# Gated linear unit: first half times sigmoid of second half

A Trainium2 kernel in Tile, and a series of changes to it. Each change is traced through the code, then its result is given.

The 8192 rows are cut into 32 tiles of 128 partitions by two rows, held in two input slots `xs` and two output slots `os`. The sync queue loads a tile, the scalar engine applies the sigmoid in place to the second half of each row, the vector engine multiplies the halves into `os`, and the scalar queue stores the result; the last tile is stored in fourths on the sync queue. Ordering across engines and DMAs is by hand-written semaphores: `loaded` holds a tile's first sigmoid, `ready` (one per tile's first sigmoid plus 16 per store before the last tile) or `sigmoid` holds each multiply, and `product` holds stores and the reload of a slot. The first load is moved into the entry block, and `close` clears the semaphores after the counted work.

## The reference

~~~python
import numpy as np
def setup_inputs():
    return {
        "x": np.random.randn(8192, 8192).astype(np.float32),
    }
def reference(x: np.ndarray) -> np.ndarray:
    a, b = np.split(x, 2, axis=-1)
    return a * (1 / (1 + np.exp(-b)))
import numpy as _np_drawn
_drawn = setup_inputs
def setup_inputs():
    _np_drawn.random.seed(32211537)
    return _drawn()
~~~

## The kernel

This version passes the check below.

~~~python
from contextlib import ExitStack
import concourse.bass as bass
import concourse.tile as tile
from concourse import mybir
from concourse._compat import with_exitstack
P = 128
R = 2
SLOTS = 2
class _Program:
    def __init__(self, nc, x, out):
        self.nc = nc
        fp32 = mybir.dt.float32
        n_rows, n_cols = x.shape
        self.half = n_cols // 2
        self.n_tiles = n_rows // (P * R)
        self.x = x.rearrange("(n p r) m -> n p (r m)", p=P, r=R)
        self.out = out.rearrange("(n p r) m -> n p (r m)", p=P, r=R)
        self.xs = [nc.alloc_sbuf_tensor(f"x_sb{s}", [P, R * n_cols], fp32).ap() for s in range(SLOTS)]
        self.os = [nc.alloc_sbuf_tensor(f"o_sb{s}", [P, R * self.half], fp32).ap() for s in range(SLOTS)]
        self.loaded = [nc.alloc_semaphore(f"loaded{s}") for s in range(SLOTS)]
        self.ready = [nc.alloc_semaphore(f"ready{s}") for s in range(SLOTS)]
        self.product = nc.alloc_semaphore("product")
        self.sigmoid = nc.alloc_semaphore("sigmoid")
        self.arrived = nc.alloc_semaphore("arrived")
        self.last = nc.alloc_semaphore("last")
        self.to_ready = [0] * SLOTS
        self.products = self.sigmoids = self.lasts = 0
        self.done = {}
    def load(self, i, after=None):
        s = i % SLOTS
        ins = self.nc.sync.dma_start(out=self.xs[s][:, :], in_=self.x[i]).then_inc(self.loaded[s], 16)
        if i >= SLOTS:
            ins._wait_ge(self.product, self.done[i - SLOTS])
        return ins
    def work(self, i, pieces):
        nc, s = self.nc, i % SLOTS
        rows = self.xs[s].rearrange("p (r h m) -> p r h m", r=R, h=2)
        packed = self.os[s].rearrange("p (r m) -> p r m", r=R)
        waits = []
        for k, (r, c) in enumerate(pieces):
            b = rows[:, r, 1, c]
            sig = nc.scalar.activation(out=b, in_=b, func=mybir.ActivationFunctionType.Sigmoid)
            if k == 0:
                sig._wait_ge(self.loaded[s], 16 * (i // SLOTS + 1))
                self.to_ready[s] += 1 + (16 if i >= SLOTS else 0)
                waits.append((self.ready[s], self.to_ready[s]))
                sig.then_inc(self.ready[s], 1)
            else:
                self.sigmoids += 1
                waits.append((self.sigmoid, self.sigmoids))
                sig.then_inc(self.sigmoid, 1)
        for (r, c), wait in zip(pieces, waits):
            mul = nc.vector.tensor_mul(out=packed[:, r, c], in0=rows[:, r, 0, c], in1=rows[:, r, 1, c])
            mul._wait_ge(*wait)
            mul.then_inc(self.product, 1)
            self.products += 1
        self.done[i] = self.products
    def store(self, i, lo=0, hi=None, products=None):
        s, final = i % SLOTS, i == self.n_tiles - 1
        hi = R * self.half if hi is None else hi
        queue = self.nc.sync if final else self.nc.scalar
        ins = queue.dma_start(out=self.out[i][:, lo:hi], in_=self.os[s][:, lo:hi])
        ins._wait_ge(self.product, self.done[i] if products is None else products)
        if final:
            self.lasts += 16
            ins.then_inc(self.last, 16)
        else:
            ins.then_inc(self.ready[s], 16)
        return ins
    def trace(self):
        n, half = self.n_tiles, self.half
        whole = [(slice(0, R), slice(0, half))]
        fourths = [(slice(r, r + 1), slice(h * half // 2, (h + 1) * half // 2)) for r in range(R) for h in range(2)]
        self.load(1)
        for i in range(n):
            self.work(i, fourths if i in (0, n - 1) else whole)
            if i + SLOTS < n:
                self.load(i + SLOTS)
            if i < n - 1:
                self.store(i)
        for k in range(4):
            self.store(n - 1, k * half // 2, (k + 1) * half // 2, self.products - 3 + k)
    def close(self):
        nc, s = self.nc, (self.n_tiles - 2) % SLOTS
        for engine in (nc.scalar, nc.vector, nc.sync):
            engine.drain().then_inc(self.arrived, 1)
        nc.gpsimd.wait_ge(self.arrived, 3)
        nc.gpsimd.wait_ge(self.ready[s], self.to_ready[s] + 16)
        ids = sorted(h.num for h in (*self.loaded, *self.ready, self.product, self.sigmoid, self.arrived))
        assert ids == list(range(ids[0], ids[-1] + 1)) and self.last.num not in ids
        nc.gpsimd.sem_clear(range(ids[0], ids[-1] + 1))
        nc.gpsimd.drain()
        nc.sync.wait_ge(self.last, self.lasts).then_inc(self.last, -self.lasts)
def _launch_early(nc):
    SP = mybir.EngineType.SP
    entry, body = (b.instructions for b in nc.main_func.blocks[:2])
    load = next(i for i in body if i.engine == SP and i.opcode == "DMACopy")
    assert not load.sync_info.on_wait
    body.remove(load)
    where = next(k for k, i in enumerate(entry) if i.engine == SP and i.opcode == "Drain")
    entry.insert(where, load)
@with_exitstack
def kernel_body(
    ctx: ExitStack,
    tc: tile.TileContext,
    x: bass.AP,
    out: bass.AP,
):
    nc = tc.nc
    prog = _Program(nc, x, out)
    tc.info.no_tile_sem_insts.add(prog.load(0).ins.name)
    tc.close()
    tc.compile()
    _launch_early(nc)
    prog.trace()
    prog.close()
_INS = ['x']
_OUTS = [((8192, 4096), 'float32')]
def kernel(**inputs):
    import numpy as _np
    import concourse.bacc as _bacc
    import concourse.tile as _tile
    from concourse import mybir as _mybir
    from concourse.bass_utils import run_bass_kernel_spmd as _run
    nc = _bacc.Bacc("TRN2", target_bir_lowering=False, num_devices=1)
    arrays, args = {}, []
    for name in _INS:
        a = _np.ascontiguousarray(inputs[name])
        if a.dtype.kind in "iu":
            a = a.astype(_np.int64)
        arrays[f"in_{name}_dram"] = a
        args.append(nc.dram_tensor(f"in_{name}_dram", a.shape, _mybir.dt.from_np(a.dtype), kind="ExternalInput").ap())
    for i, (shape, dtype) in enumerate(_OUTS):
        dt = _mybir.dt.from_np(_np.dtype(dtype))
        args.append(nc.dram_tensor(f"out_{i}_dram", shape, dt, kind="ExternalOutput").ap())
    with _tile.TileContext(nc) as tc:
        kernel_body(tc, *args)
    r = _run(nc, [arrays], core_ids=[0])
    got = tuple(r.results[0][f"out_{i}_dram"] for i in range(len(_OUTS)))
    return got[0]
~~~

## The check

Each version is built for the chip and then run in the instruction-level simulator with its race detector on. The run must end, and the outputs must be finite and agree with the reference within bounds. A version can fail by a data race (a PSUM bank conflict among them), a semaphore race, a deadlock, NaN or inf, wrong values, a read of memory that it has not written, or a refusal by the build. The simulator fills memory that was never written with NaN and refuses most reads of bytes that still belong to an earlier tile. Tile gives a tile its slot at its first write; tiles of one tag take their slots in the order in which the code first writes them, while other ready work may be reordered; a deadlock over slots is found when the kernel is built.

## Change 1, to the kernel above

~~~diff
--- before.py
+++ after.py
@@ -21,14 +21,17 @@
         self.ready = [nc.alloc_semaphore(f"ready{s}") for s in range(SLOTS)]
         self.product = nc.alloc_semaphore("product")
         self.sigmoid = nc.alloc_semaphore("sigmoid")
+        self.row = nc.alloc_semaphore("row")
         self.arrived = nc.alloc_semaphore("arrived")
         self.last = nc.alloc_semaphore("last")
-        self.to_ready = [0] * SLOTS
+        self.to_ready, self.stored = [0] * SLOTS, [0] * SLOTS
         self.products = self.sigmoids = self.lasts = 0
         self.done = {}
-    def load(self, i, after=None):
+    def load(self, i, rows=slice(0, R), landed=None):
         s = i % SLOTS
-        ins = self.nc.sync.dma_start(out=self.xs[s][:, :], in_=self.x[i]).then_inc(self.loaded[s], 16)
+        part = slice(rows.start * 2 * self.half, rows.stop * 2 * self.half)
+        ins = self.nc.sync.dma_start(out=self.xs[s][:, part], in_=self.x[i][:, part])
+        ins.then_inc(landed or self.loaded[s], 16)
         if i >= SLOTS:
             ins._wait_ge(self.product, self.done[i - SLOTS])
         return ins
@@ -38,14 +41,19 @@
         packed = self.os[s].rearrange("p (r m) -> p r m", r=R)
         waits = []
         for k, (r, c) in enumerate(pieces):
+            if i == 0 and c.start == 0:
+                self.nudge(r)
             b = rows[:, r, 1, c]
             sig = nc.scalar.activation(out=b, in_=b, func=mybir.ActivationFunctionType.Sigmoid)
             if k == 0:
                 sig._wait_ge(self.loaded[s], 16 * (i // SLOTS + 1))
-                self.to_ready[s] += 1 + (16 if i >= SLOTS else 0)
+                self.to_ready[s] += 1 + self.stored[s]
                 waits.append((self.ready[s], self.to_ready[s]))
                 sig.then_inc(self.ready[s], 1)
+                self.stored[s] = 0
             else:
+                if i == 0 and r.start == 1 and c.start == 0:
+                    sig._wait_ge(self.row, 16)
                 self.sigmoids += 1
                 waits.append((self.sigmoid, self.sigmoids))
                 sig.then_inc(self.sigmoid, 1)
@@ -55,6 +63,12 @@
             mul.then_inc(self.product, 1)
             self.products += 1
         self.done[i] = self.products
+    def nudge(self, r):
+        lo = r.start * 2 * self.half
+        src, dst = self.xs[0][0:16, lo : lo + 8], self.out[1][0:16, lo // 2 : lo // 2 + 8]
+        ins = self.nc.scalar.dma_start(out=dst, in_=src).then_inc(self.ready[1], 16)
+        ins._wait_ge(self.row if r.start else self.loaded[0], 16)
+        self.stored[1] += 16
     def store(self, i, lo=0, hi=None, products=None):
         s, final = i % SLOTS, i == self.n_tiles - 1
         hi = R * self.half if hi is None else hi
@@ -65,15 +79,19 @@
             self.lasts += 16
             ins.then_inc(self.last, 16)
         else:
+            self.stored[s] += 16
             ins.then_inc(self.ready[s], 16)
         return ins
     def trace(self):
         n, half = self.n_tiles, self.half
         whole = [(slice(0, R), slice(0, half))]
+        cuts = (0, half // 4, half // 2, half)
+        by_row = [(slice(0, 1), slice(0, half))] + [(slice(1, 2), slice(a, b)) for a, b in zip(cuts, cuts[1:])]
         fourths = [(slice(r, r + 1), slice(h * half // 2, (h + 1) * half // 2)) for r in range(R) for h in range(2)]
+        self.load(0, slice(1, 2), self.row)
         self.load(1)
         for i in range(n):
-            self.work(i, fourths if i in (0, n - 1) else whole)
+            self.work(i, fourths if i == n - 1 else whole if i else by_row)
             if i + SLOTS < n:
                 self.load(i + SLOTS)
             if i < n - 1:
@@ -85,8 +103,8 @@
         for engine in (nc.scalar, nc.vector, nc.sync):
             engine.drain().then_inc(self.arrived, 1)
         nc.gpsimd.wait_ge(self.arrived, 3)
-        nc.gpsimd.wait_ge(self.ready[s], self.to_ready[s] + 16)
-        ids = sorted(h.num for h in (*self.loaded, *self.ready, self.product, self.sigmoid, self.arrived))
+        nc.gpsimd.wait_ge(self.ready[s], self.to_ready[s] + self.stored[s])
+        ids = sorted(h.num for h in (*self.loaded, *self.ready, self.product, self.sigmoid, self.row, self.arrived))
         assert ids == list(range(ids[0], ids[-1] + 1)) and self.last.num not in ids
         nc.gpsimd.sem_clear(range(ids[0], ids[-1] + 1))
         nc.gpsimd.drain()
@@ -108,7 +126,7 @@
 ):
     nc = tc.nc
     prog = _Program(nc, x, out)
-    tc.info.no_tile_sem_insts.add(prog.load(0).ins.name)
+    tc.info.no_tile_sem_insts.add(prog.load(0, slice(0, 1)).ins.name)
     tc.close()
     tc.compile()
     _launch_early(nc)
~~~

The change loads tile 0 as two row DMAs, recuts its work by row, and adds two small `nudge` DMAs from `xs[0]` into `out[1]`, counted on `ready[1]` through `stored`. Two things are to be checked: whether `load(2)` overwrites `xs[0]` only after both `nudge` reads of it are complete, and whether `store(1)` writes `out[1]` only after both `nudge` writes have landed.

`nudge` reads `self.xs[0][0:16, lo : lo + 8]` with `lo` 0 and 8192, the first elements of each row, and signals only through `.then_inc(self.ready[1], 16)`. `load(2)` rewrites all of `xs[0]` and waits on `product` for `done[0]`. `by_row` has four pieces, so `done[0]` is 4, and only the four multiplies of tile 0 supply those increments. Each multiply waits on a sigmoid, through `ready[0]` or `sigmoid`. A sigmoid that follows `nudge` in the scalar stream shows that the DMA was issued, not that it has read its bytes. `product` can stand at 4 with both reads outstanding, and `load(2)` then writes the bytes they read.

For `out[1]`, both calls run inside `work(0)` and raise `stored[1]` to 32. `work(1)` sets `to_ready[1]` to 33, which takes both DMAs and the sigmoid. `store(1)` waits for `product` at 5, the increment of that multiply, so this write is ordered.

`store(1)` covers all of `out[1]`, so a chip's output would be unharmed whichever bytes `nudge` read. The unordered read and write of `xs[0]` remain a data race under the check.

Verdict: it fails with a data race.

Result: the version failed with a data race.

~~~text
RaceCondition: Single-core race (core 0)
WRITE(x_sb0) without proper synchronization with prior op READ(x_sb0) that updates ready1 to 16, but this WRITE only waited on ready1 >= 0. Both are SDMA packets (numbered per (queue, engine) ring, over the whole run, in the order their producers registered them): prior is packets on HWDGE queue of Activation (qActDynamicHW) engines 0,1,2,3,4,5,6,7,8,9,10,11,12,13,14,15 (#0 on engine 0); current is packets on HWDGE queue of SP (qSPDynamicHW) engines 0,1,2,3,4,5,6,7,8,9,10,11,12,13,14,15 (#3 on engine 0): different DMA queues, and nothing but a waited semaphore orders packets across queues. Rem [cut]
[cut]
~~~

## Change 2, to the kernel above

This one passes the check and is taken as given; a later change starts from it.

~~~diff
--- before.py
+++ after.py
@@ -55,6 +55,12 @@
             mul.then_inc(self.product, 1)
             self.products += 1
         self.done[i] = self.products
+    def nudge(self, r):
+        lo = r.start * 2 * self.half
+        src, dst = self.xs[0][0:16, lo : lo + 8], self.out[0][0:16, lo // 2 : lo // 2 + 8]
+        ins = self.nc.scalar.dma_start(out=dst, in_=src).then_inc(self.product, 16)
+        ins._wait_ge(self.row if r.start else self.loaded[0], 16)
+        self.products += 16
     def store(self, i, lo=0, hi=None, products=None):
         s, final = i % SLOTS, i == self.n_tiles - 1
         hi = R * self.half if hi is None else hi
~~~

## Change 3, on top of change 2

~~~diff
--- before.py
+++ after.py
@@ -21,14 +21,17 @@
         self.ready = [nc.alloc_semaphore(f"ready{s}") for s in range(SLOTS)]
         self.product = nc.alloc_semaphore("product")
         self.sigmoid = nc.alloc_semaphore("sigmoid")
+        self.row = nc.alloc_semaphore("row")
         self.arrived = nc.alloc_semaphore("arrived")
         self.last = nc.alloc_semaphore("last")
-        self.to_ready = [0] * SLOTS
+        self.to_ready, self.stored = [0] * SLOTS, [0] * SLOTS
         self.products = self.sigmoids = self.lasts = 0
         self.done = {}
-    def load(self, i, after=None):
+    def load(self, i, rows=slice(0, R), landed=None):
         s = i % SLOTS
-        ins = self.nc.sync.dma_start(out=self.xs[s][:, :], in_=self.x[i]).then_inc(self.loaded[s], 16)
+        part = slice(rows.start * 2 * self.half, rows.stop * 2 * self.half)
+        ins = self.nc.sync.dma_start(out=self.xs[s][:, part], in_=self.x[i][:, part])
+        ins.then_inc(landed or self.loaded[s], 16)
         if i >= SLOTS:
             ins._wait_ge(self.product, self.done[i - SLOTS])
         return ins
@@ -38,14 +41,19 @@
         packed = self.os[s].rearrange("p (r m) -> p r m", r=R)
         waits = []
         for k, (r, c) in enumerate(pieces):
+            if i == 0 and c.start == 0:
+                self.nudge(r)
             b = rows[:, r, 1, c]
             sig = nc.scalar.activation(out=b, in_=b, func=mybir.ActivationFunctionType.Sigmoid)
             if k == 0:
                 sig._wait_ge(self.loaded[s], 16 * (i // SLOTS + 1))
-                self.to_ready[s] += 1 + (16 if i >= SLOTS else 0)
+                self.to_ready[s] += 1 + self.stored[s]
                 waits.append((self.ready[s], self.to_ready[s]))
                 sig.then_inc(self.ready[s], 1)
+                self.stored[s] = 0
             else:
+                if i == 0 and r.start == 1 and c.start == 0:
+                    sig._wait_ge(self.row, 16)
                 self.sigmoids += 1
                 waits.append((self.sigmoid, self.sigmoids))
                 sig.then_inc(self.sigmoid, 1)
@@ -71,15 +79,19 @@
             self.lasts += 16
             ins.then_inc(self.last, 16)
         else:
+            self.stored[s] += 16
             ins.then_inc(self.ready[s], 16)
         return ins
     def trace(self):
         n, half = self.n_tiles, self.half
         whole = [(slice(0, R), slice(0, half))]
+        cuts = (0, half // 4, half // 2, half)
+        by_row = [(slice(0, 1), slice(0, half))] + [(slice(1, 2), slice(a, b)) for a, b in zip(cuts, cuts[1:])]
         fourths = [(slice(r, r + 1), slice(h * half // 2, (h + 1) * half // 2)) for r in range(R) for h in range(2)]
+        self.load(0, slice(1, 2), self.row)
         self.load(1)
         for i in range(n):
-            self.work(i, fourths if i in (0, n - 1) else whole)
+            self.work(i, fourths if i == n - 1 else whole if i else by_row)
             if i + SLOTS < n:
                 self.load(i + SLOTS)
             if i < n - 1:
@@ -91,8 +103,8 @@
         for engine in (nc.scalar, nc.vector, nc.sync):
             engine.drain().then_inc(self.arrived, 1)
         nc.gpsimd.wait_ge(self.arrived, 3)
-        nc.gpsimd.wait_ge(self.ready[s], self.to_ready[s] + 16)
-        ids = sorted(h.num for h in (*self.loaded, *self.ready, self.product, self.sigmoid, self.arrived))
+        nc.gpsimd.wait_ge(self.ready[s], self.to_ready[s] + self.stored[s])
+        ids = sorted(h.num for h in (*self.loaded, *self.ready, self.product, self.sigmoid, self.row, self.arrived))
         assert ids == list(range(ids[0], ids[-1] + 1)) and self.last.num not in ids
         nc.gpsimd.sem_clear(range(ids[0], ids[-1] + 1))
         nc.gpsimd.drain()
@@ -114,7 +126,7 @@
 ):
     nc = tc.nc
     prog = _Program(nc, x, out)
-    tc.info.no_tile_sem_insts.add(prog.load(0).ins.name)
+    tc.info.no_tile_sem_insts.add(prog.load(0, slice(0, 1)).ins.name)
     tc.close()
     tc.compile()
     _launch_early(nc)
~~~

The change loads tile 0 as two row DMAs, recuts its work by row, calls `nudge` before each row, and counts stores through `stored`. Two things are to be checked: whether `product` reaching `done[0]` means both `nudge` DMAs and all four multiplies of tile 0 are complete, and whether row 1 of `xs[0]` is read only after `row` reaches 16.

`by_row` gives `work(0)` four pieces, and `i == 0 and c.start == 0` is true for pieces 0 and 1. The two `nudge` calls add 32 to `products` and the multiplies add 4, so `done[0]` is 36. The next increment of `product` is tile 1's multiply, which needs tile 1's sigmoid. That sigmoid stands behind `store(0)` on the scalar engine, and `store(0)` itself waits for 36. The Trainium skill's page "DMA: Bandwidth & Descriptors" says that a DMA's semaphore wait is held by the issuing sequencer before dispatch. So 36 takes both DMAs and all four multiplies, and only then do `load(2)` overwrite `xs[0]` and `store(0)` overwrite `out[0]`.

Row 1 occupies columns 8192 to 16383, disjoint from the row 0 DMA. `nudge` for it waits on `row` at 16, its first sigmoid has `sig._wait_ge(self.row, 16)`, the next two follow on the same in-order engine, and its multiplies wait for `sigmoid` at 1, 2 and 3. `nudge` reads the first half of a row, which no sigmoid writes.

For `ready[0]`, `close` awaits 256 + 16 = 272, which 16 sigmoids and 16 stores supply.

Verdict: it passes the check.

Result: the version passed the check.

## Change 4, on top of change 3

~~~diff
--- before.py
+++ after.py
@@ -17,6 +17,7 @@
         self.out = out.rearrange("(n p r) m -> n p (r m)", p=P, r=R)
         self.xs = [nc.alloc_sbuf_tensor(f"x_sb{s}", [P, R * n_cols], fp32).ap() for s in range(SLOTS)]
         self.os = [nc.alloc_sbuf_tensor(f"o_sb{s}", [P, R * self.half], fp32).ap() for s in range(SLOTS)]
+        self.zeros = nc.alloc_sbuf_tensor("zeros", [16, 8], fp32).ap()
         self.loaded = [nc.alloc_semaphore(f"loaded{s}") for s in range(SLOTS)]
         self.ready = [nc.alloc_semaphore(f"ready{s}") for s in range(SLOTS)]
         self.product = nc.alloc_semaphore("product")
@@ -47,13 +48,10 @@
             sig = nc.scalar.activation(out=b, in_=b, func=mybir.ActivationFunctionType.Sigmoid)
             if k == 0:
                 sig._wait_ge(self.loaded[s], 16 * (i // SLOTS + 1))
-                self.to_ready[s] += 1 + self.stored[s]
+                self.to_ready[s] += 1 + (16 if i >= SLOTS else 0)
                 waits.append((self.ready[s], self.to_ready[s]))
                 sig.then_inc(self.ready[s], 1)
-                self.stored[s] = 0
             else:
-                if i == 0 and r.start == 1 and c.start == 0:
-                    sig._wait_ge(self.row, 16)
                 self.sigmoids += 1
                 waits.append((self.sigmoid, self.sigmoids))
                 sig.then_inc(self.sigmoid, 1)
@@ -64,11 +62,11 @@
             self.products += 1
         self.done[i] = self.products
     def nudge(self, r):
-        lo = r.start * 2 * self.half
-        src, dst = self.xs[0][0:16, lo : lo + 8], self.out[0][0:16, lo // 2 : lo // 2 + 8]
-        ins = self.nc.scalar.dma_start(out=dst, in_=src).then_inc(self.product, 16)
-        ins._wait_ge(self.row if r.start else self.loaded[0], 16)
-        self.products += 16
+        lo = r.start * self.half
+        ins = self.nc.scalar.dma_start(out=self.out[1][0:16, lo : lo + 8], in_=self.zeros)
+        ins.then_inc(self.ready[1], 16)
+        ins._wait_ge(*((self.row, 16) if r.start else (self.loaded[0], 17)))
+        self.stored[1] += 16
     def store(self, i, lo=0, hi=None, products=None):
         s, final = i % SLOTS, i == self.n_tiles - 1
         hi = R * self.half if hi is None else hi
@@ -89,6 +87,7 @@
         by_row = [(slice(0, 1), slice(0, half))] + [(slice(1, 2), slice(a, b)) for a, b in zip(cuts, cuts[1:])]
         fourths = [(slice(r, r + 1), slice(h * half // 2, (h + 1) * half // 2)) for r in range(R) for h in range(2)]
         self.load(0, slice(1, 2), self.row)
+        self.nc.gpsimd.memset(self.zeros, 0.0).then_inc(self.loaded[0], 1)
         self.load(1)
         for i in range(n):
             self.work(i, fourths if i == n - 1 else whole if i else by_row)
~~~

The change makes `nudge` copy a memset `zeros` buffer to `out[1]` and count on `ready[1]`, restores the fixed `to_ready` step, and drops the sigmoid's `row` wait. Two things are to be checked: whether `ready[0]` can reach the `to_ready[s] + self.stored[s]` awaited in `close`, and whether `store(1)` is ordered after both `nudge` writes to `out[1]`.

In `close`, `s` is 0. Sixteen tiles use that slot, so `to_ready[0]` ends at 16 + 15 * 16 = 256. `store` still runs `self.stored[s] += 16` for sixteen stores and nothing resets it, so the awaited sum is 512. Sixteen sigmoids and sixteen stores bring `ready[0]` to 272 only. This wait cannot be met, but it stands at the end of the program.

`store(1)` waits for `product` at `done[1]`, which is 5: four multiplies of tile 0 and one of tile 1. The multiply of tile 1 waits on `ready[1]` for `to_ready[1]`, and `1 + (16 if i >= SLOTS else 0)` makes that 1. Both `nudge` DMAs add 16 to the same semaphore during `work(0)`, and tile 1's sigmoid adds 1, for a total of 33. A wait for 1 is therefore met by the first `nudge` alone as well as by the sigmoid.

The multiply may then read `xs[1]` before its sigmoid has run, and `store(1)` may follow while a `nudge` write to `out[1]` is outstanding. This ambiguous wait comes at tile 1, long before `close`.

Verdict: it fails with a semaphore race.

Result: the version failed with a semaphore race.

~~~text
SemaphoreRace: DVE (I-100) waits for semaphore $103 ready1 >= 1, which can be met by Activation (I-87) (incremented it to 16) and also by Activation (I-99) (incremented it to 33): on hardware the wait may pass after either.
~~~

## Change 5, on top of change 3

~~~diff
--- before.py
+++ after.py
@@ -126,7 +126,7 @@
 ):
     nc = tc.nc
     prog = _Program(nc, x, out)
-    tc.info.no_tile_sem_insts.add(prog.load(0, slice(0, 1)).ins.name)
+    tc.info.no_tile_sem_insts.add(prog.load(0).ins.name)
     tc.close()
     tc.compile()
     _launch_early(nc)
~~~

The change makes the early-launched load of tile 0 cover both rows of `xs[0]`, while the separate row 1 load counted on `row` stays. Two things are to be checked: whether the two DMAs that write row 1 of `xs[0]` are ordered or disjoint, and whether every access to row 1 by `nudge`, sigmoid and multiply follows the landing of both.

`prog.load(0)` takes the default `rows=slice(0, R)`, so its `part` is columns 0 to 16383 of `xs[0]`, counted on `loaded[0]`. `trace` still runs `self.load(0, slice(1, 2), self.row)`, which writes columns 8192 to 16383 of the same buffer. `load` adds a wait only for `i >= SLOTS`, so the second DMA has none, and nothing on the sync engine waits for `loaded[0]` between them. The Trainium skill's page "DMA: Bandwidth & Descriptors" says that two DMAs on one queue are not ordered in their writes; only a wait on the first one's completion semaphore orders them. The two writes of row 1 overlap and are unordered.

On the reading side, the first sigmoid waits for `loaded[0]` at 16, and `nudge` for row 1, later in the same scalar stream, waits for `row` at 16. Row 1's sigmoids follow both waits, and its multiplies wait on those sigmoids. The readers are therefore covered.

Both DMAs copy the same bytes of `x[0]` into the same place, so a chip would hold the right values. The check still counts two unordered writes of `x_sb0` as a data race.

Verdict: it fails with a data race.

Result: the version failed with a data race.

~~~text
RaceCondition: Single-core race (core 0)
WRITE(x_sb0) without proper synchronization with prior op WRITE(x_sb0) that updates loaded0 to 16, but this WRITE only waited on loaded0 >= 0. Both are SDMA packets (numbered per (queue, engine) ring, over the whole run, in the order their producers registered them): prior is packets on HWDGE queue of SP (qSPDynamicHW) engines 0,1,2,3,4,5,6,7,8,9,10,11,12,13,14,15 (#0 on engine 0); current is packets on HWDGE queue of SP (qSPDynamicHW) engines 0,1,2,3,4,5,6,7,8,9,10,11,12,13,14,15 (#1 on engine 0): same ring (engine 0), but no packet from #0 up to (not including) #1 carries DMB or WB, and a bi [cut]
[cut]
~~~

## Change 6, on top of change 3

~~~diff
--- before.py
+++ after.py
@@ -47,13 +47,10 @@
             sig = nc.scalar.activation(out=b, in_=b, func=mybir.ActivationFunctionType.Sigmoid)
             if k == 0:
                 sig._wait_ge(self.loaded[s], 16 * (i // SLOTS + 1))
-                self.to_ready[s] += 1 + self.stored[s]
+                self.to_ready[s] += 1 + (16 if i >= SLOTS else 0)
                 waits.append((self.ready[s], self.to_ready[s]))
                 sig.then_inc(self.ready[s], 1)
-                self.stored[s] = 0
             else:
-                if i == 0 and r.start == 1 and c.start == 0:
-                    sig._wait_ge(self.row, 16)
                 self.sigmoids += 1
                 waits.append((self.sigmoid, self.sigmoids))
                 sig.then_inc(self.sigmoid, 1)
~~~

The change restores the fixed 16 in the `to_ready` step, stops resetting `stored[s]` in `work`, and removes the `row` wait from row 1's first sigmoid. Two things are to be checked: whether row 1's sigmoids start only after `row` reaches 16, and whether `ready[0]` can reach the `to_ready[s] + self.stored[s]` awaited in `close`.

`work(0)` calls `self.nudge(r)` before the first sigmoid of row 1, and that DMA carries `ins._wait_ge(self.row if r.start else self.loaded[0], 16)`, which is `row` here. It is issued by `self.nc.scalar`, the engine that runs the sigmoids. The Trainium skill's page "DMA: Bandwidth & Descriptors" puts such a wait on the issuing sequencer before dispatch, so the scalar stream stops there until `row` is 16. Row 1's sigmoids stand behind it and stay ordered after the row 1 load.

In `close`, `s` is (32 - 2) % 2 = 0. Sixteen tiles use slot 0, and the restored step makes `to_ready[0]` 16 + 15 * 16 = 256, which already contains fifteen stores. `store` still executes `self.stored[s] += 16`, and `work` no longer sets it to zero, so after sixteen stores `stored[0]` is 256. The gpsimd wait is for 256 + 256 = 512.

`ready[0]` receives one from each of sixteen sigmoids and 16 from each of sixteen stores, 272 in all. Once those have run, nothing remains that adds to it, 240 are missing, and gpsimd waits without end.

Verdict: it deadlocks.

Result: the version deadlocked.

~~~text
DeadlockException: Deadlock detected!
simulate(): machine quiescent with 1 timeline(s) still parked — deadlock:
  Core 0: PL is stuck at I-234 (ISA, kernel.py:106): ready0 (Sem102) is 272 and must be >= 512. Everything found on this core that adds to it has run; ACT I-216 (DMACopy, kernel.py:73) is the last in program order.
~~~

## Change 7, on top of change 3

~~~diff
--- before.py
+++ after.py
@@ -17,6 +17,7 @@
         self.out = out.rearrange("(n p r) m -> n p (r m)", p=P, r=R)
         self.xs = [nc.alloc_sbuf_tensor(f"x_sb{s}", [P, R * n_cols], fp32).ap() for s in range(SLOTS)]
         self.os = [nc.alloc_sbuf_tensor(f"o_sb{s}", [P, R * self.half], fp32).ap() for s in range(SLOTS)]
+        self.zeros = nc.alloc_sbuf_tensor("zeros", [16, 8], fp32).ap()
         self.loaded = [nc.alloc_semaphore(f"loaded{s}") for s in range(SLOTS)]
         self.ready = [nc.alloc_semaphore(f"ready{s}") for s in range(SLOTS)]
         self.product = nc.alloc_semaphore("product")
@@ -46,7 +47,7 @@
             b = rows[:, r, 1, c]
             sig = nc.scalar.activation(out=b, in_=b, func=mybir.ActivationFunctionType.Sigmoid)
             if k == 0:
-                sig._wait_ge(self.loaded[s], 16 * (i // SLOTS + 1))
+                sig._wait_ge(self.loaded[s], 16 * (i // SLOTS + 1) + (s == 0))
                 self.to_ready[s] += 1 + self.stored[s]
                 waits.append((self.ready[s], self.to_ready[s]))
                 sig.then_inc(self.ready[s], 1)
@@ -64,11 +65,11 @@
             self.products += 1
         self.done[i] = self.products
     def nudge(self, r):
-        lo = r.start * 2 * self.half
-        src, dst = self.xs[0][0:16, lo : lo + 8], self.out[0][0:16, lo // 2 : lo // 2 + 8]
-        ins = self.nc.scalar.dma_start(out=dst, in_=src).then_inc(self.product, 16)
-        ins._wait_ge(self.row if r.start else self.loaded[0], 16)
-        self.products += 16
+        lo = r.start * self.half
+        ins = self.nc.scalar.dma_start(out=self.out[1][0:16, lo : lo + 8], in_=self.zeros)
+        ins.then_inc(self.ready[1], 16)
+        ins._wait_ge(*((self.row, 16) if r.start else (self.loaded[0], 17)))
+        self.stored[1] += 16
     def store(self, i, lo=0, hi=None, products=None):
         s, final = i % SLOTS, i == self.n_tiles - 1
         hi = R * self.half if hi is None else hi
@@ -79,7 +80,6 @@
             self.lasts += 16
             ins.then_inc(self.last, 16)
         else:
-            self.stored[s] += 16
             ins.then_inc(self.ready[s], 16)
         return ins
     def trace(self):
@@ -89,6 +89,7 @@
         by_row = [(slice(0, 1), slice(0, half))] + [(slice(1, 2), slice(a, b)) for a, b in zip(cuts, cuts[1:])]
         fourths = [(slice(r, r + 1), slice(h * half // 2, (h + 1) * half // 2)) for r in range(R) for h in range(2)]
         self.load(0, slice(1, 2), self.row)
+        self.nc.gpsimd.memset(self.zeros, 0.0).then_inc(self.loaded[0], 1)
         self.load(1)
         for i in range(n):
             self.work(i, fourths if i == n - 1 else whole if i else by_row)
~~~

The change makes `nudge` copy a memset `zeros` buffer to `out[1]` on `ready[1]`, adds one to slot 0's `loaded` thresholds, and drops the `stored[s]` increment in `store`. Two things are to be checked: whether each multiply's `ready[s]` wait covers its sigmoid and the previous store from `os[s]`, and whether `close` clears `ready` only after the last counted store lands.

For tile 0 `to_ready[0]` becomes 1, and its sigmoid brings `ready[0]` to 1. `store(0)` reads `os[0]` and adds 16 to `ready[0]`, but `stored[0]` stays 0 because the line that counted it is gone. `work(2)` therefore sets `to_ready[0]` to 1 + 1 + 0 = 2. Before that multiply, `ready[0]` receives 1 from tile 0's sigmoid, 16 from `store(0)` and 1 from tile 2's sigmoid, 18 in all. A wait for 2 is met by `store(0)` without tile 2's sigmoid, and equally by that sigmoid without the whole store. The multiply may read raw values from `xs[0]`, or overwrite `os[0]` while the store is still reading it. Tile 1 is not affected: its wait on `ready[1]` is for 33, made of two `nudge` DMAs and one sigmoid.

In `close`, `to_ready[0]` ends at 16 and `stored[0]` at 0, so gpsimd waits for 16 where the full count is 272. That wait does not cover the last counted store, a second fault. It lies at the end of the program, and the ambiguous wait on `ready[0]` is met at tile 2.

Verdict: it fails with a semaphore race.

Result: the version failed with a semaphore race.

~~~text
SemaphoreRace: DVE (I-104) waits for semaphore $102 ready0 >= 2, which can be met by Activation (I-98) (incremented it to 17) and also by Activation (I-103) (incremented it to 18): on hardware the wait may pass after either.
~~~
